# A change to a kernel

A Trainium2 kernel in Tile. Each change is traced through the code before it is run; then its result is given, and at the end why.

## The inputs

From the reference program:

~~~python
D_MODEL = 1024
BATCH = 1
SEQ = 2048
DEPTH = 1
DEC_BATCH = 8
DEC_SEQ = 4
PAST_LEN = 8192
PAGE_SIZE = 128
HEAD_DIM = 64
N_ATT_HEADS = 8
ATT_WIDTH = N_ATT_HEADS * HEAD_DIM
ATT_SCALE = HEAD_DIM ** -0.5
DILATED_GROUPS = ((128, 1), (512, 4), (2048, 16))
WINDOW_MAX = 2048
BAND_BLOCK = 128
ROPE_THETA = 10000.0
N_RET_HEADS = 4
RET_QK_DIM = 64
RET_V_DIM = 128
RET_QK_WIDTH = N_RET_HEADS * RET_QK_DIM
RET_V_WIDTH = N_RET_HEADS * RET_V_DIM
RET_CHUNK = 128
MIX_WIDTH = RET_V_WIDTH + ATT_WIDTH
IN_WIDTHS = (RET_QK_WIDTH, RET_QK_WIDTH, RET_V_WIDTH, RET_V_WIDTH, ATT_WIDTH, ATT_WIDTH, ATT_WIDTH)
IN_WIDTH = 2 * RET_QK_WIDTH + 2 * RET_V_WIDTH + 3 * ATT_WIDTH
D_FF = -(-8 * D_MODEL // (3 * 256)) * 256
N_MOD = 6
EPS = 1e-6
kernel_name = 'hymba_retention_dilated_attn_step'
_drawn_inputs = setup_inputs
def setup_inputs(seed: int = 0) -> dict:
    key = jax.random.key(seed)
    ks = jax.random.split(key, 18)
    buf = min(WINDOW_MAX, PAST_LEN)
    def nrm(k, shape, scale):
        return jax.random.normal(k, shape, jnp.float32) * scale
    return {
        'x_prompt': nrm(ks[0], (BATCH, SEQ, D_MODEL), 1.0),
        'x_sample': nrm(ks[1], (DEC_BATCH, DEC_SEQ, D_MODEL), 1.0),
        'cache_attn_k': nrm(ks[2], (DEPTH, DEC_BATCH, buf, N_ATT_HEADS, HEAD_DIM), 1.0),
        'cache_attn_v': nrm(ks[3], (DEPTH, DEC_BATCH, buf, N_ATT_HEADS, HEAD_DIM), 1.0),
        'state_ret': nrm(ks[4], (DEPTH, DEC_BATCH, N_RET_HEADS, RET_QK_DIM, RET_V_DIM), 1.0),
        'c_prompt': nrm(ks[5], (BATCH, D_MODEL), 1.0),
        'c_sample': nrm(ks[6], (DEC_BATCH, D_MODEL), 1.0),
        'w_ada': nrm(ks[7], (DEPTH, D_MODEL, N_MOD * D_MODEL), 0.5 * D_MODEL ** -0.5),
        'b_ada': nrm(ks[8], (DEPTH, N_MOD * D_MODEL), 0.02),
        'norm1_g': 1.0 + nrm(ks[9], (DEPTH, D_MODEL), 0.02),
        'w_in': nrm(ks[10], (DEPTH, D_MODEL, IN_WIDTH), D_MODEL ** -0.5),
        'w_out': nrm(ks[11], (DEPTH, MIX_WIDTH, D_MODEL), MIX_WIDTH ** -0.5),
        'norm2_g': 1.0 + nrm(ks[12], (DEPTH, D_MODEL), 0.02),
        'w_gate': nrm(ks[13], (DEPTH, D_MODEL, D_FF), D_MODEL ** -0.5),
        'w_up': nrm(ks[14], (DEPTH, D_MODEL, D_FF), D_MODEL ** -0.5),
        'w_down': nrm(ks[15], (DEPTH, D_FF, D_MODEL), D_FF ** -0.5),
        'final_g': 1.0 + nrm(ks[16], (D_MODEL,), 0.02),
    }
def setup_inputs(seed=0):
    import zlib
    import numpy as np
    out = dict(_drawn_inputs(seed))
    spreads = {}
    factors = {'cache_attn_k': 2.982, 'norm2_g': 8.0, 'final_g': 2.853}
    for name, (base, spread) in spreads.items():
        noise = np.random.default_rng([zlib.crc32(name.encode()), seed]).standard_normal(out[name].shape)
        drawn = base * np.exp(spread * noise) if base else spread * noise
        out[name] = jnp.asarray(drawn.astype(out[name].dtype))
    for name, factor in factors.items():
        out[name] = (out[name] * factor).astype(out[name].dtype)
    return out
~~~

## The kernel

This version passes the check below. Parts that the changes do not touch are left out, as marked.

~~~python
from contextlib import ExitStack
import concourse.bass as bass
import concourse.tile as tile
from concourse import mybir
from concourse._compat import with_exitstack
F32 = mybir.dt.float32
F32R = mybir.dt.float32r
AF = mybir.ActivationFunctionType
ALU = mybir.AluOpType
PSUM = bass.MemoryType.PSUM
DRAM = bass.MemoryType.DRAM
T, DM, NS, NB, NT4 = 2048, 1024, 32, 8, 4
HD, NAH, NRH, RV = 64, 8, 4, 128
DFF, NFF = 2816, 22
EPS = 1e-6
# ... lines 16 to 21 left out
def _constants():
# ... lines 23 to 31 left out
    def rot(pos):
        out = np.zeros((len(pos), 2, 3, 2, 32), f)
        for i, fr in enumerate((rfreq, afreq)):
            ang = pos.astype(f)[:, None] * fr[None, :]
            co, si = np.cos(ang.astype(np.float64)).astype(f), np.sin(ang.astype(np.float64)).astype(f)
            for v, s in enumerate((f(1.0), f(0.125))):
# ... lines 38 to 41 left out
    c["rot"] = rot(np.arange(T))
    spos = 8192 + np.arange(NS) % 4
# ... lines 44 to 81 left out
def hybrid_step(ctx: ExitStack, tc: tile.TileContext, i: dict, o: dict):
    nc = tc.nc
    pe, act, dve, pool, sp = nc.tensor, nc.scalar, nc.vector, nc.gpsimd, nc.sync
    def f32(ap):
        return ap.bitcast(F32)
    def rr(ap):
        return ap.bitcast(F32R)
    def dma(dst, src):
        sp.dma_start(f32(dst) if dst.dtype == F32R else dst, f32(src) if src.dtype == F32R else src)
    stores = [[], []]
    def later(dst, src):
        stores[1].append((dst, src))
# ... lines 94 to 101 left out
    def phase():
        s = ExitStack()
        def pools(name, bufs, space=None):
            uid[0] += 1
            kw = {"reuse_waits": "tile"} if space is None else {"space": space, "reuse_waits": "tile"}
            return s.enter_context(tc.tile_pool(name=f"{name}{uid[0]}", bufs=bufs, **kw))
        return s, pools
    const = ctx.enter_context(tc.tile_pool(name="const", bufs=1))
    dram = ctx.enter_context(tc.tile_pool(name="dram", bufs=1, space=DRAM))
    d_g = dram.tile([9, 2, DM], F32, name="d_g")
    d_qk = [[dram.tile([512, T], F32R, name=f"d_qk{a}{b}") for b in range(2)] for a in range(2)]
    d_v = dram.tile([T, NAH, 128], F32R, name="d_v")
    d_r = dram.tile([T, 1536], F32, name="d_r")
    d_mix = [dram.tile([1024, T], F32R, name=f"d_mix{a}") for a in range(2)]
    d_x1 = dram.tile([T, DM], F32, name="d_x1")
    d_h2 = [dram.tile([DM, T + NS], F32R, name=f"d_h2{a}") for a in range(2)]
    d_mx = [dram.tile([2, T], F32, name=f"d_mx{h}") for h in range(NAH)]
    d_den = [dram.tile([2, T], F32, name=f"d_den{h}") for h in range(NAH)]
    d_nm = [dram.tile([2, T], F32R, name=f"d_nm{h}") for h in range(NAH)]
    d_x1s = dram.tile([NS, DM], F32, name="d_x1s")
    d_zs = dram.tile([NS, 3072], F32, name="d_zs")
    ident = const.tile([128, 128], F32, name="ident")
    identr = const.tile([128, 128], F32R, name="identr")
    nhalf = const.tile([128, 4], F32, name="nhalf")
    zero = const.tile([128, 64], F32, name="zero")
    modA = [const.tile([128, 8, 9], F32, name=f"modA{n}") for n in range(2)]
    modB = [const.tile([128, 8, 9], F32, name=f"modB{n}") for n in range(2)]
# ... lines 129 to 131 left out
    def rstd_of(dst, ssum, n, tmp):
        dve.tensor_scalar(tmp, ssum, 1.0 / n, EPS, ALU.mult, ALU.add)
        w = dst.shape[-1]
        pool.tensor_tensor(dst, tmp, nhalf[0:dst.shape[0], 0:w], ALU.pow)
    def rotate(dst, src, tab, kind, tmp_pool, np_, name):
        t1 = tmp_pool.tile([np_, 512], F32, tag="rt1", name="rt1")
        t2 = tmp_pool.tile([np_, 512], F32, tag="rt2", name="rt2")
        if kind == 0:
# ... lines 140 to 142 left out
            dve.tensor_tensor(v(t1), v(src), cos.to_broadcast([np_, 2, 8, 32]), ALU.mult)
            dve.tensor_tensor(hv(t2, 0), hv(src, 1), nsin.to_broadcast([np_, 2, 4, 32]), ALU.mult)
            dve.tensor_tensor(hv(t2, 1), hv(src, 0), sin.to_broadcast([np_, 2, 4, 32]), ALU.mult)
        else:
            s = 1 if kind == 1 else 0
            cos, sin, nsin = (tab[:, 0, j, s].rearrange("p (o d) -> p o d", o=1) for j in range(3))
            v = lambda a: a.rearrange("p (g d) -> p g d", d=32)
            hv = lambda a, k: a.rearrange("p (g k d) -> p g k d", k=2, d=32)[:, :, k, :]
            dve.tensor_tensor(v(t1), v(src), cos.to_broadcast([np_, 16, 32]), ALU.mult)
            dve.tensor_tensor(hv(t2, 0), hv(src, 1), nsin.to_broadcast([np_, 8, 32]), ALU.mult)
            dve.tensor_tensor(hv(t2, 1), hv(src, 0), sin.to_broadcast([np_, 8, 32]), ALU.mult)
        pool.tensor_tensor(dst, t1, t2, ALU.add)
    def ada_put(seg, half, v):
        ks = slice(4 * half, 4 * half + 4)
        which = seg // 3
        if seg in (0, 3):
            dve.tensor_copy(modB[which][:, ks], v)
        else:
            g = ng[which][:, ks].rearrange("p (k o) -> p k o", o=1)
            dve.scalar_tensor_tensor(modA[which][:, ks], v, 1.0, g.to_broadcast([128, 4, 9]), ALU.add, ALU.mult)
# ... lines 163 to 177 stand in the diff
            stg = P("stg", 2)
            psz = P("psz", 4, PSUM)
            pst = P("pst", 4, PSUM)
# ... lines 181 to 189 stand in the diff
            adar = []
            for n in range(4):
                for q in range(4):
                    t = hT.tile([128, 2, 512], F32, tag="hh" if q % 2 == 0 else "hl", name="adar")
# ... lines 194 to 203 stand in the diff
            jobs = [(hf, c) for hf in range(2) for c in range(6)]
            pieces = [(j, p) for j in range(len(jobs)) for p in range(8)]
            raws, whls = {}, {}
            nload, nsplit = [0], [0]
            def load_next():
                if nload[0] < len(pieces):
                    j, p = pieces[nload[0]]
                    nload[0] += 1
                    n = jobs[j][1]
                    t = wraw.tile([128, 512], F32, tag="raw", name="raw")
                    dma(t, i["w_in"][0, p * 128:(p + 1) * 128, n * 512:(n + 1) * 512])
                    raws[j, p] = t
            def split_next(eng=None):
                if nsplit[0] < len(pieces):
                    j, p = pieces[nsplit[0]]
                    nsplit[0] += 1
                    if p == 0:
                        whls[j] = [whl.tile([128, 8, 512], F32R, tag=f"w{a}", name=f"w{a}") for a in range(2)]
                    hi, lo = whls[j]
                    t = raws.pop((j, p))
                    act.copy(hi[:, p], t)
                    (eng or pool).tensor_tensor(lo[:, p], t, f32(hi[:, p]), ALU.subtract)
            def ada_chunk(n):
                ps = psz.tile([128, 512], F32, tag="z", name="adaps")
# ... lines 228 to 255 stand in the diff
                    pt = pst.tile([128, 512], F32, tag="T", name="xT")
                    for k in range(4):
                        pe.transpose(pt[:, k * 128:(k + 1) * 128], xn[:, (4 * g + k) * 128:(4 * g + k + 1) * 128], ident)
                    for k in range(4):
# ... lines 260 to 290 stand in the diff
                act.copy(hi, z)
                pool.tensor_tensor(lo, z, f32(hi), ALU.subtract)
                return t, which, hi, lo
            def qk_T(t, which, hi, lo):
                for a, s in enumerate((hi, lo)):
                    pt = pst.tile([128, 512], F32, tag="T", name="qkT")
                    for k in range(4):
                        pe.transpose(rr(pt[:, k * 128:(k + 1) * 128]), s[:, k * 128:(k + 1) * 128], identr)
                    g = stg.tile([128, 4, 128], F32R, tag=f"g{a}", name=f"g{a}")
                    (act.copy if a == 0 else dve.tensor_copy)(g, pt.rearrange("p (k n) -> p k n", k=4))
                    later(d_qk[which][a][:, t * 128:(t + 1) * 128].rearrange("(k p) n -> p k n", p=128), g)
            def gemm(t, c, j):
                hi, lo = whls[j]
                hh, hl = hTs[t]
                ps = psz.tile([128, 512], F32, tag="z", name="z")
# ... lines 306 to 311 left out
            def evac(t, c, ps):
                r0 = t * 128
                if c in (0, 3, 4):
                    tab = tabs.pop((t, c))
                if c == 0:
                    z = zp.tile([128, 512], F32, tag="z", name="zq")
                    rotate(z, ps, tab, 0, rp, 128, "r")
                    later(d_r[r0:r0 + 128, 0:512], z)
                elif c == 1:
                    z = zp.tile([128, 512], F32, tag="z", name="zv")
                    act.copy(z, ps)
                    later(d_r[r0:r0 + 128, 512:1024], z)
                elif c == 2:
                    z = zp.tile([128, 512], F32, tag="z", name="zg")
                    act.activation(z, ps, AF.Silu)
                    later(d_r[r0:r0 + 128, 1024:1536], z)
                elif c in (3, 4):
                    z = zp.tile([128, 512], F32, tag="z", name="zqk")
# ... lines 330 to 333 left out
                else:
                    z = zp.tile([128, 512], F32, tag="z", name="zav")
# ... lines 336 to 340 left out
                    pool.tensor_tensor(v[:, :, 0:64], zv, f32(v[:, :, 64:128]), ALU.subtract)
# ... lines 342 to 348 left out
            def sample_chunk(c, j):
                hi, lo = whls[j]
                ps = psz.tile([128, 512], F32, tag="z", name="zsps")
                for w_i, w in enumerate((hi, lo)):
                    for k in range(8):
                        pe.matmul(ps[0:64, :], hsT[:, k, :], w[:, k, :], start=(w_i == 0 and k == 0),
                                  stop=(w_i == 1 and k == 7))
                s = zp.tile([128, 512], F32, tag="z", name="zs")[0:NS]
                act.copy(s, ps[32:64, :])
                dve.tensor_tensor(s, ps[0:32, :], s, ALU.add)
                if c in (0, 3, 4):
                    rotate(s, s, rots[:, 1 if c else 0].rearrange("p (o a) v d -> p o a v d", o=1), max(0, c - 2), rp, NS, "s")
                elif c == 2:
                    act.activation(s, s, AF.Silu)
                if c >= 4:
                    later(o[("new_k_sample", "new_v_sample")[c - 4]][0].rearrange("b t h d -> (b t) (h d)"), s)
                later(d_zs[:, c * 512:(c + 1) * 512], s)
            act.activation(cin, cin, AF.Silu)
            pc = pst.tile([128, 512], F32, tag="T", name="cT")
            pcv = pc[:, 0:72].rearrange("p (k c) -> p k c", c=9)
            for k in range(8):
                pe.transpose(pcv[:, k, :], cin[:, k * 128:(k + 1) * 128], ident[0:9, 0:9])
            act.copy(csT, pcv)
# ... lines 372 to 397 stand in the diff
                    t = hf * 8 + s
                    load_next()
# ... lines 400 to 433 stand in the diff
                qk_T(*pend.pop(0))
            settle()
    def attention():
        st, P = phase()
        with st:
            one = P("ao", 1)
            qkp = P("aqk", 3)
            mp = P("am", 2)
            jk = P("aj", 2)
            pp = P("ap", 2)
            ptp = P("apt", 4)
            yp = P("ay", 2)
            fin = P("afin", 3)
            rbp = P("arb", 4)
# ... lines 448 to 454 left out
            k2s = [one.tile([128, T], F32R, name=f"k2{a}") for a in range(3)]
# ... lines 456 to 459 left out
            def load_qk(h):
                d = H[h] = {}
                ks = qkp.tile([128, T], F32R, tag="k", name="kst")
                qh = qkp.tile([128, T], F32R, tag="qh", name="qhh")
                ql = qkp.tile([128, T], F32R, tag="ql", name="qll")
# ... lines 465 to 485 left out
            for b in range(4):
                for j in range(2):
                    groups.append([unit(4, b, 2 * j + e) for e in range(2)])
                for j in range(2):
                    groups.append([unit(1, 4 * b + 2 * j + e) for e in range(2)])
            NG = len(groups)
            def row_max(h, gi):
# ... lines 493 to 496 left out
                for step, t0, prev, _, _, mc in groups[gi]:
# ... lines 498 to 505 left out
                    todo.append((s, n, mc, off))
                junk = jk.tile([128, 512], F32, tag="j", name="junk")
                for s, n, mc, off in todo:
                    dve.tensor_tensor_reduce(out=junk[:, off - n:off], in0=s, in1=mask[:, 256 - n:256], scale=1.0, scalar=-3.0e38,
                                             op0=ALU.add, op1=ALU.max, accum_out=d["m"][:, mc:mc + 1])
# ... lines 511 to 525 left out
            def stats2(h):
# ... lines 527 to 532 left out
                dve.scalar_tensor_tensor(n[:, 1], r[:, 0], -1.0, f32(n[:, 0]), ALU.mult, ALU.subtract)
# ... lines 534 to 538 left out
            def weights(h, gi):
# ... lines 540 to 544 left out
                if len(set(ns)) == 1:
                    m_ = mk[:, 0:ns[0]].rearrange("p (o n) -> p o n", o=1).to_broadcast([128, len(ns), ns[0]])
# ... lines 547 to 549 left out
                for x, (step, t0, _, nxt, kt, _) in enumerate(groups[gi]):
# ... lines 551 to 567 left out
                (dve if gi in DV else pool).tensor_tensor(lo[:, 0:off], p[:, 0:off], f32(hi[:, 0:off]), ALU.subtract)
                return h, gi, hi, lo
            ACC = {}
            def values(h, gi, hi, lo):
                d = H[h]
                if gi == 0:
                    d["y"] = yp.tile([66, T], F32, tag="y", name="y")
# ... lines 575 to 579 left out
                for j, (step, t0, _, nxt, kt, _) in enumerate(groups[gi]):
                    n = 256 if nxt else 128
                    for e in range(n // 128):
                        q0 = t0 + 128 * step * e
                        cs = slice(off + 128 * e, off + 128 * e + 128)
                        if step == 16:
                            todo.append(("d", slice(128 * j, 128 * j + 128), step, kt, cs))
                        else:
                            todo.append((q0 // 512, q0 % 512 // (128 if step == 1 else 1), step, kt, cs))
                    off += n
                for x, (b, oc, step, kt, cs) in enumerate(todo):
                    v = {16: v16, 1: v1s[h % 2], 4: v4s[h % 2]}[step]
                    if b not in ACC:
                        ACC[b] = pA.tile([128, 512], F32, tag="A", name="acc")
                        first = True
                    else:
                        first = x == 0 and gi < 4
# ... lines 597 to 600 left out
                    elif step == 4:
# ... lines 602 to 607 left out
                    pe.matmul(o_[0:66], v[:, kt, 64:130], ph, start=first, stop=False)
                    pe.matmul(o_[0:64], v[:, kt, 0:64], ph, start=False, stop=False)
                    pe.matmul(o_[0:66], v[:, kt, 64:130], pl, start=False, stop=last)
                if gi < 4:
                    ov = d["y"].rearrange("p (u r) -> p r u", r=16)[:, 4 * gi:4 * gi + 4]
                    act.copy(ov, ACC.pop("d")[0:66].rearrange("p (r u) -> p r u", r=4))
                elif (gi - 4) % 4 == 3:
                    s = slice(512 * bank, 512 * bank + 512)
                    y = d["y"][:, s].rearrange("p (i r) -> p r i", r=4)
                    dve.tensor_tensor(y, ACC.pop(bank)[0:66].rearrange("p (r i) -> p r i", r=4), y, ALU.add)
# ... lines 618 to 632 left out
            def load_rb(h, q):
                rb = H[h]["rb", q] = rbp.tile([64, 512], F32, tag="rb", name="rb")
                dma(rb, d_den[h][1:2, 512 * q:512 * q + 512].to_broadcast([64, 512]))
# ... lines 636 to 641 left out
            def finish2(h, bank):
                s = slice(512 * bank, 512 * bank + 512)
                rb = H[h].pop(("rb", bank))
# ... lines 645 to 647 left out
                dve.tensor_tensor(lo, rb, f32(hi), ALU.subtract)
                r0 = 512 + h * 64
                for a, t in enumerate((hi, lo)):
                    later(d_mix[a][r0:r0 + 64, s], t)
                if bank == 3:
                    H.pop(h)
            load_qk(0)
            dma(mask, i["k_mask"])
            junk = jk.tile([128, 512], F32, tag="j", name="junk")[:, 0:256]
            dma(junk, i["k_maskt"])
            for a in range(2):
                v = junk if a == 0 else junk.rearrange("p (e i r) -> p e r i", r=4, i=32)
# ... lines 660 to 662 left out
            for a in range(3):
                dve.tensor_scalar(k2s[a][64:66], zero[64:66, 0:1].to_broadcast([2, T]), 1.0, None, ALU.add)
            for t in [v16] + v1s + v4s:
                pool.tensor_scalar(t[:, :, 128:130], zero[:, 0:32].rearrange("p (b d) -> p b d", d=2), 1.0, None, ALU.add)
# ... lines 667 to 675 left out
            for n in range(A0, NAH * NG + LAG + 18):
                tick()
                h, s = divmod(n, NG)
                if 0 <= h < NAH:
                    q.append(weights(h, s))
                    if s == 0 and h + 2 < NAH:
                        load_qk(h + 2)
                for ha in range(1, NAH):
# ... lines 684 to 687 left out
                    for x, f in enumerate((stats1, stats1w, None, stats1r, None, stats2, stats2w, None, stats2r)):
                        if f and sa == AN + x:
                            f(ha)
                for f in due.pop(n, []):
                    f()
                if q and (len(q) > LAG or h == NAH):
                    a = q.pop(0)
                    f = values(*a)
                    if f and f[1] == 3:
                        for x, g in ((1, den1), (3, den1r), (5, den2), (6, den2w), (8, den2r)):
                            due.setdefault(n + x, []).append(lambda h=a[0], g=g: g(h))
                        for b in range(4):
                            due.setdefault(n + 10 + b, []).append(lambda h=a[0], b=b: finish1(h, b))
                            due.setdefault(n + 11 + b, []).append(lambda h=a[0], b=b: finish2(h, b))
# ... lines 702 to 708 left out
    def mixing():
        st, P = phase()
        with st:
# ... lines 712 to 739 left out
            def rk(c):
                d = S[c]
                kz = d["kz"] = wk.tile([128, 256], F32, tag="kz", name="kz")
                pool.tensor_tensor(kz.rearrange("p (h d) -> p h d", d=64), d["z"][:, 256:512].rearrange("p (h d) -> p h d", d=64),
                                   xz.rearrange("p (h o) -> p h o", o=1).to_broadcast([128, 4, 64]), ALU.mult)
            def r1(c):
                d = S[c]
                z = d["z"]
                pt = pT.tile([128, 512], F32, tag="T", name="rT")
# ... lines 749 to 765 left out
            def r3(c):
# ... lines 767 to 779 left out
                for h in range(4):
                    act.activation(y[:, h], op[:, h], AF.Square, accum_out=st4[:, 0, h:h + 1])
                pool.tensor_scalar(st4[:, 1], st4[:, 0], 1.0 / RV, EPS, ALU.mult, ALU.add)
                pool.tensor_tensor(st4[:, 2], st4[:, 1], nhalf, ALU.pow)
                for h in range(4):
# ... lines 785 to 787 left out
                    if c:
                        dve.scalar_tensor_tensor(r, r, _gpow(h, 128), u, ALU.mult, ALU.add)
# ... lines 790 to 794 left out
            def r4(c):
                d = S.pop(c)
                pt = pT.tile([128, 512], F32, tag="T", name="ryT")
# ... lines 798 to 803 left out
                dve.tensor_tensor(lo, v, f32(hi), ALU.subtract)
                for a, s in enumerate((hi, lo)):
# ... lines 806 to 809 left out
            def ada_load():
                if apieces:
                    n, q = apieces.pop(0)
                    t = arp.tile([128, 2, 512], F32, tag="r", name="ar")
                    dma(t, i["w_ada"][0, q * 256:(q + 1) * 256, n * 512:(n + 1) * 512].rearrange("(k p) n -> p k n", p=128))
                    if q == 0:
                        b = A[n] = amod.tile([9, 512], F32, tag="b", name="ab")
                        dma(b, i["b_ada"][:, n * 512:(n + 1) * 512].to_broadcast([9, 512]))
                    araw.append((n, q, t))
            def ada_split():
                if araw:
                    n, q, t = araw.pop(0)
# ... lines 822 to 824 left out
                    pool.tensor_tensor(lo[:, 0], t[:, 0], f32(hi[:, 0]), ALU.subtract)
                    dve.tensor_tensor(lo[:, 1], t[:, 1], f32(hi[:, 1]), ALU.subtract)
                    A.setdefault("q", []).append((n, q, hi, lo))
            def ada_mm():
                if not A.get("q"):
                    return
                n, q, hi, lo = A["q"].pop(0)
                if q == 0:
                    A["ps"] = pD.tile([128, 512], F32, tag="d", name="adaps")
# ... lines 834 to 837 left out
                if q == 3:
                    m = amod.tile([9, 512], F32, tag="m", name="am")
                    act.copy(m, ps[32:41, :])
                    dve.tensor_tensor(m, ps[0:9, :], m, ALU.add)
                    dve.tensor_tensor(m, m, A.pop(n), ALU.add)
                    if n // 2 in (2, 5):
                        later(d_g[:, n // 6, 512 * (n % 2):512 * (n % 2) + 512], m)
                    else:
                        A["T"] = (n, m)
            def ada_T():
                if "T" not in A:
                    return
                n, m = A.pop("T")
                pt = pT.tile([128, 512], F32, tag="T", name="adaT")
# ... lines 852 to 870 left out
            zs = one.tile([NS, 2560], F32, name="zs")
            def sa1():
                pt = pT.tile([128, 512], F32, tag="T", name="sqT")
# ... lines 874 to 878 left out
                dve.tensor_tensor(kn[1], kv_, f32(kn[0]), ALU.subtract)
                for k in range(4):
                    for e in range(2):
# ... lines 882 to 884 left out
                        dve.tensor_tensor(qb[1][ps, k, :, 2 * k + e, :], src, f32(qb[0][ps, k, :, 2 * k + e, :]), ALU.subtract)
            def sr1():
                pool.tensor_tensor(qx.rearrange("p (h d) -> p h d", d=64), zs[:, 0:256].rearrange("p (h d) -> p h d", d=64),
                                   sx[:, 0].rearrange("p (h o) -> p h o", o=1).to_broadcast([32, 4, 64]), ALU.mult)
            def sr2():
                pt = pT.tile([128, 512], F32, tag="T", name="srT")
# ... lines 891 to 913 left out
            def sr5():
# ... lines 915 to 917 left out
                for h in range(4):
                    act.activation(ys[:, h * 128:(h + 1) * 128], pt[0:32, h * 128:(h + 1) * 128], AF.Square,
                                   accum_out=st4s[:, 0, h:h + 1])
                pool.tensor_scalar(st4s[:, 1], st4s[:, 0], 1.0 / RV, EPS, ALU.mult, ALU.add)
                pool.tensor_tensor(st4s[:, 2], st4s[:, 1], nhalf[0:32], ALU.pow)
# ... lines 923 to 926 left out
            def sr6():
                pt = pT.tile([128, 512], F32, tag="T", name="syT")
# ... lines 929 to 932 left out
                dve.tensor_tensor(mixs[:, 0:4, 32:64], v, f32(mixs[:, 0:4, 0:32]), ALU.subtract)
            KZ = {}
            def sk(b):
                k = KZ[b] = swk.tile([32, 4, 64], F32, tag="kzb", name="kzb")
                pool.tensor_tensor(k, zs[:, 256:512].rearrange("p (h d) -> p h d", d=64),
                                   sx[:, 1 + b].rearrange("p (h o) -> p h o", o=1).to_broadcast([32, 4, 64]), ALU.mult)
            def su(b):
                k = KZ.pop(b)
# ... lines 941 to 944 left out
                for h in range(4):
                    pr, off = h // 2, 64 * (h % 2)
                    r = st0[off:off + 64, b, pr, :]
                    dve.scalar_tensor_tensor(r, r, _gpow(h, 4), pu[off:off + 64, pr * 256 + 2 * off:pr * 256 + 2 * off + 128], ALU.mult,
                                             ALU.add)
# ... lines 950 to 953 left out
            def load_kv(which, x):
# ... lines 955 to 957 left out
                t = raw[which, x] = kvp.tile([128, 512], F32, tag=which, name=f"s{which}")
                f = i[f"cache_attn_{which}"][0, b].rearrange("s h d -> s (h d)")
# ... lines 960 to 963 left out
                if which == "v" and n == 0:
                    vn = raw["n", b] = vnp.tile([4, 512], F32, tag="vn", name="vn")
                    dma(vn, d_zs[4 * b:4 * b + 4, 2560:3072])
            def k_T(x):
                k = raw.pop(("k", x))
                pt = pT.tile([128, 512], F32, tag="T", name="skT")
# ... lines 970 to 975 left out
                dve.tensor_tensor(kl, v, f32(kh), ALU.subtract)
                KT[x] = (kh, kl)
            def scores(x):
                b, n = divmod(x, 7)
                kh, kl = KT.pop(x)
                if n == 0:
                    B[b] = dict(S=swk.tile([32, 900], F32, tag="S", name="sS"), m=smr.tile([32, 4], F32, tag="m", name="sm"))
                if n in (0, 4):
                    B[b]["ps"] = pS.tile([128, 512], F32, tag="s", name="sps")
# ... lines 985 to 987 left out
                if n == 6:
                    parts.append((kn[0], kn[1], slice(4 * b, 4 * b + 4), slice(384, 388)))
                for y, (h_, l_, ks, os) in enumerate(parts):
                    for j in range(4):
                        for pi, (qa, ka) in enumerate(((0, h_), (0, l_), (1, h_))):
# ... lines 993 to 995 left out
                if n in (3, 6):
                    hf = n // 4
                    w = 388 if hf else 512
                    dve.tensor_tensor_reduce(out=d["S"][:, 512 * hf:512 * hf + w], in0=ps[0:32, 0:w],
                                             in1=smask[:, 512 * hf:512 * hf + w], scale=1.0, scalar=-3.0e38, op0=ALU.add,
                                             op1=ALU.max, accum_out=d["m"][:, hf:hf + 1])
                if n == 6:
# ... lines 1003 to 1005 left out
                    act.activation(S_, S_, AF.Exp, bias=m[:, 0:1], accum_out=m[:, 2:3])
                    dve.reciprocal(m[:, 3:4], m[:, 2:3])
            def weights_T(b):
                S_ = B[b]["S"]
                pt = pT.tile([128, 512], F32, tag="T", name="sPT")
# ... lines 1011 to 1017 left out
                dve.tensor_tensor(PT[:, 0:7, 32:64], pv, f32(PT[:, 0:7, 0:32]), ALU.subtract)
                dve.tensor_tensor(PT[0:4, 7, 32:64], pt[0:4, 224:256], f32(PT[0:4, 7, 0:32]), ALU.subtract)
            def v_split(x):
                b, n = divmod(x, 7)
                v = raw.pop(("v", x))
# ... lines 1023 to 1025 left out
                pool.tensor_tensor(vl, v, f32(vh), ALU.subtract)
                VH[x] = (vh, vl)
                if n == 0:
                    vn = raw.pop(("n", b))
# ... lines 1030 to 1032 left out
                    pool.tensor_tensor(vnl, vn, f32(vnh), ALU.subtract)
                    VH["n", b] = (vnh, vnl)
            def values(x):
# ... lines 1036 to 1040 left out
                for a, v in enumerate(VH.pop(x)):
                    pe.matmul(po[0:64], d["PT"][:, n, :], v, start=(n == 0 and a == 0), stop=False)
                if n == 6:
                    for a, v in enumerate(VH.pop(("n", b))):
# ... lines 1045 to 1047 left out
                    dve.tensor_tensor(t, po[0:32], t, ALU.add)
                    dve.scalar_tensor_tensor(t, t, d["m"][:, 3:4], sblk, ALU.mult, ALU.mult)
            def gather(b):
                t = B.pop(b)["t"]
                py = pT.tile([128, 512], F32, tag="T", name="sY")
# ... lines 1053 to 1056 left out
                dve.tensor_tensor(mixs[:, 4:8, 32 + 4 * b:36 + 4 * b], v, f32(mixs[:, 4:8, 4 * b:4 * b + 4]), ALU.subtract)
# ... lines 1058 to 1073 left out
            zb = zero[:, 0:1].to_broadcast([128, 1024])
# ... lines 1075 to 1080 left out
            act.copy(cs2.rearrange("p k c -> p (k c)"), zero[:, 0:1].to_broadcast([128, 336]))
            act.copy(cs2[:, :, 0:9], csT)
            dve.tensor_tensor(cs2[:, :, 32:41], csT, f32(cs2[:, :, 0:9]), ALU.subtract)
# ... lines 1084 to 1089 left out
            for s in range(NP + VL + 3):
# ... lines 1091 to 1114 left out
                elif p == 1 and c < 16:
# ... lines 1116 to 1118 left out
                elif p == 2 and 0 <= c - 1 < 16:
# ... lines 1120 to 1132 left out
                if s >= 2 and side:
                    f = side.pop(0)
                    if f:
                        f()
            while araw or A.get("q") or "T" in A:
# ... lines 1138 to 1142 left out
    CH = [(0, 256), (256, 384), (640, 384)]
    def phase_out(h2):
        st, P = phase()
        with st:
            one = P("oo", 1)
            mx = P("omx", 2)
            xp = P("ox", 2)
            x1p = P("ox1", 2)
            xnp = P("oxn", 2)
# ... lines 1152 to 1155 left out
            pst = P("opt", 4, PSUM)
            w = [one.tile([128, 8, DM], F32R, name=f"wo{a}") for a in range(2)]
            g1 = one.tile([128, DM], F32, name="g1b")
# ... lines 1159 to 1164 left out
            def load_x(t):
                x = Xs[t] = xp.tile([128, DM], F32, tag="x", name="ox")
                dma(x, i["x_prompt"][0, t * 128:(t + 1) * 128, :])
            load(0)
            for k in range(8):
                t = (xp, x1p, xnp)[k % 3].tile([128, DM], F32, tag=("x", "x1", "xn")[k % 3], name="wor")
                dma(t, i["w_out"][0, k * 128:(k + 1) * 128, :])
                act.copy(w[0][:, k], t)
                dve.tensor_tensor(w[1][:, k], t, f32(w[0][:, k]), ALU.subtract)
            dma(g1, d_g[0:1, 0, :].to_broadcast([128, DM]))
            def stage1(t):
                m = L.pop(t)
# ... lines 1177 to 1193 left out
            def stage1e(t, pss):
                x = Xs.pop(t)
                x1 = x1p.tile([128, DM], F32, tag="x1", name="x1")
                s3 = smo.tile([128, 4], F32, tag="s3", name="os3")
                xn = Xn[t] = xnp.tile([128, DM], F32, tag="xn", name="oxn")
# ... lines 1199 to 1208 left out
            def stage2(t):
                xn = Xn.pop(t)
                h = h_p.tile([128, 8, 128], F32, tag="h", name="oh")
                for g in range(2):
                    pt = pst.tile([128, 512], F32, tag="T", name="oT")
# ... lines 1214 to 1233 left out
            SM = {}
            def sample1():
# ... lines 1236 to 1239 left out
                xs = xp.tile([128, DM], F32, tag="x", name="oxs")[0:NS]
# ... lines 1241 to 1252 left out
                xn = SM["xn"] = one.tile([NS, DM], F32, name="oxns")
                s3 = smo.tile([128, 4], F32, tag="s3", name="os3")
# ... lines 1255 to 1257 left out
            def sample2():
                xn = SM["xn"]
                pt = pst.tile([128, 512], F32, tag="T", name="oTs")
# ... lines 1261 to 1296 left out
    def phase_ff(h2):
        st, P = phase()
        with st:
# ... lines 1300 to 1364 left out
            def gate_up(n, c):
# ... lines 1366 to 1370 left out
                c0, np_ = CH[c]
# ... lines 1372 to 1421 left out
            X = {"as": one.tile([NS, DM], F32, name="fas")}
# ... lines 1423 to 1434 left out
            def pre(hf, t):
                x = X.pop((hf, t))
                if t < 8:
                    a, g, np_ = accs[t], g2, 128
                else:
                    a, g, np_ = X["as"], X["g2s"], NS
# ... lines 1441 to 1463 left out
            def fin_rms(hf, t):
                x = TM[hf, t]
                np_ = 128 if t < 8 else NS
                a = accs[t] if t < 8 else X["as"]
                s3 = smf.tile([128, 3], F32, tag="s3", name="fs3")[0:np_]
# ... lines 1469 to 1472 left out
            def fin_out(hf, t):
                x = TM.pop((hf, t))
                np_ = 128 if t < 8 else NS
# ... lines 1476 to 1537 left out
        st, P = phase()
# ... lines 1539 to 1553 left out
def kernel(**inputs):
# ... lines 1555 to 1559 left out
    def give(key, a):
        a = np.ascontiguousarray(a)
        arrays[f"in_{key}"] = a
        ins[key] = nc.dram_tensor(f"in_{key}", a.shape, mybir.dt.from_np(a.dtype), kind="ExternalInput").ap()
# ... lines 1564 to 1573 left out
~~~

## The check

Each version is built for the chip and then run in the instruction-level simulator with its race detector on. The run must end, and the outputs must be finite and agree with the reference within bounds. A version can fail by a data race, a semaphore race, a deadlock, NaN or inf, wrong values, a read of memory that it has not written, or a refusal by the build. The simulator fills memory that was never written with NaN and refuses most reads of bytes that still belong to an earlier tile. Tile gives a tile its slot at its first write; tiles of one tag take their slots in the order in which the code first writes them, while other ready work may be reordered; a deadlock over slots is found when the kernel is built.

## Change 1, to the kernel above

~~~diff
--- before.py
+++ after.py
@@ -163,15 +163,16 @@
     def phase_in():
         st, P = phase()
         with st:
-            wraw = P("wraw", 4)
+            wraw = P("wraw", 3)
             whl = P("whl", 2)
             hT = P("hT", 8)
             xp = P("xp", 2)
             tp = P("tp", 2)
-            sm = P("sm", 4)
+            sm = P("sm", 6)
             one = P("one", 1)
             rp = P("rp", 1)
             xnp = P("xnp", 2)
+            jk = P("jk", 1)
             rotp = P("rotp", 3)
             zp = P("zp", 3)
             zhp = P("zhp", 2)
@@ -181,9 +182,15 @@
             rots = one.tile([NS, 2, 3, 2, 32], F32, name="rots")
             cin = xp.tile([128, DM], F32, tag="x", name="cin")[0:9]
             hsT = one.tile([128, 8, 64], F32R, name="hsT")
-            mods = one.tile([9, 512], F32, name="mods")
-            bada = xnp.tile([128, 2, 512], F32, tag="xn", name="bada")[0:9]
-            bada2 = xnp.tile([128, 2, 512], F32, tag="xn", name="bada2")[0:9]
+            bada = []
+            def load_bada(n):
+                t = zp.tile([128, 512], F32, tag="z", name="bada")[0:9]
+                dma(t, i["b_ada"][:, n * 512:(n + 1) * 512].to_broadcast([9, 512]))
+                bada.append(t)
+            xts, xns, s3s, hTs = {}, {}, {}, {}
+            def load_x(t):
+                xts[t] = xp.tile([128, DM], F32, tag="x", name="x")
+                dma(xts[t], i["x_prompt"][0, t * 128:(t + 1) * 128, :])
             dma(cin[0:1, :], i["c_prompt"])
             dma(cin[1:9, :], i["c_sample"])
             dma(ident, i["k_ident"])
@@ -194,10 +201,12 @@
                     dma(t, i["w_ada"][0, q * 256:(q + 1) * 256, n * 512:(n + 1) * 512].rearrange("(k p) n -> p k n", p=128))
                     adar.append(t)
                 if n == 0:
-                    for b_, t_ in enumerate((bada, bada2)):
-                        dma(t_, i["b_ada"][:, b_ * 1024:(b_ + 1) * 1024].rearrange("o (k n) -> o k n", k=2).to_broadcast([9, 2, 512]))
+                    for b_ in range(3):
+                        load_bada(b_)
                     for m in range(2):
                         dma(ng[m], i[f"norm{m + 1}_g"][0].rearrange("(k p) -> p k", p=128))
+                if n == 0:
+                    load_x(0)
             dve.memset(nhalf, -0.5)
             dve.memset(zero, 0.0)
             dve.tensor_copy(identr, ident)
@@ -228,28 +237,25 @@
                 for k in range(8):
                     pe.matmul(ps[0:9, :], csT[:, k, :], adar[4 * n + k // 2][:, k % 2], start=(k == 0), stop=(k == 7))
                 seg = n // 2
-                m = mods
-                dve.tensor_tensor(m, ps[0:9, :], (bada, bada2)[seg][:, n % 2], ALU.add)
+                m = bada.pop(0)
+                dve.tensor_tensor(m, ps[0:9, :], m, ALU.add)
                 pt = pst.tile([128, 512], F32, tag="T", name="adaT")
                 v = pt[:, 0:36].rearrange("p (k c) -> p k c", c=9)
                 for k in range(4):
                     pe.transpose(v[:, k, :], m[:, k * 128:(k + 1) * 128], ident[0:9, 0:9])
                 ada_put(seg, n % 2, v)
-            xts = {}
-            def load_x(t):
-                xts[t] = xp.tile([128, DM], F32, tag="x", name="x")
-                dma(xts[t], i["x_prompt"][0, t * 128:(t + 1) * 128, :])
-            hTs = {}
-            xns = {}
-            def norm1a(t):
-                x = xts.pop(t)
-                xn = xnp.tile([128, DM], F32, tag="xn", name="xn")
-                s3 = sm.tile([128, 3], F32, tag="s3", name="s3")
-                act.activation(xn, x, AF.Square, accum_out=s3[:, 0:1])
-                rstd_of(s3[:, 2:3], s3[:, 0:1], DM, s3[:, 1:2])
-                dve.tensor_scalar(xn, x, s3[:, 2:3], None, ALU.mult)
-                xns[t] = xn
-            def norm1b(t):
+            def sumsq(x, key, np_):
+                s3 = s3s[key] = sm.tile([128, 3], F32, tag="s3", name="s3")[0:np_]
+                junk = jk.tile([128, DM], F32, tag="j", name="junk")[0:np_]
+                act.activation(junk, x, AF.Square, accum_out=s3[:, 0:1])
+                pool.tensor_scalar(s3[:, 1:2], s3[:, 0:1], 1.0 / DM, EPS, ALU.mult, ALU.add)
+                pool.tensor_tensor(s3[:, 2:3], s3[:, 1:2], nhalf[0:np_, 0:1], ALU.pow)
+            def norm_a(t):
+                sumsq(xts[t], t, 128)
+            def norm_x(t):
+                xn = xns[t] = xnp.tile([128, DM], F32, tag="xn", name="xn")
+                dve.tensor_scalar(xn, xts.pop(t), s3s.pop(t)[:, 2:3], None, ALU.mult)
+            def norm_b(t):
                 xn = xns.pop(t)
                 h = tp.tile([128, 8, 128], F32, tag="h", name="h")
                 for g in range(2):
@@ -260,31 +266,36 @@
                         kk = 4 * g + k
                         dve.tensor_scalar(h[:, kk], pt[:, k * 128:(k + 1) * 128], modA[0][:, kk, 0:1], modB[0][:, kk, 0:1],
                                           ALU.mult, ALU.add)
+                return t, h
+            def norm_h(t, h):
                 hh = hT.tile([128, 8, 128], F32R, tag="hh", name="hh")
                 hl = hT.tile([128, 8, 128], F32R, tag="hl", name="hl")
                 act.copy(hh, h)
                 pool.tensor_tensor(hl, h, f32(hh), ALU.subtract)
                 hTs[t] = (hh, hl)
-            def norm_sample(x, hilo_hi, hilo_lo, which, ppool):
-                s3 = sm.tile([128, 3], F32, tag="s3", name="s3")
-                xsn = xnp.tile([128, DM], F32, tag="xn", name="xsn")[0:NS]
-                act.activation(xsn, x, AF.Square, accum_out=s3[0:NS, 0:1])
-                rstd_of(s3[0:NS, 2:3], s3[0:NS, 0:1], DM, s3[0:NS, 1:2])
-                dve.tensor_scalar(xsn, x, s3[0:NS, 2:3], None, ALU.mult)
-                pt = ppool.tile([128, 512], F32, tag="T", name="xsT")
+            XS = {}
+            def load_xs():
+                XS["x"] = xp.tile([128, DM], F32, tag="x", name="xs")[0:NS]
+                dma(XS["x"], i["x_sample"].rearrange("b t d -> (b t) d"))
+            def xs_x():
+                XS["n"] = xnp.tile([128, DM], F32, tag="xn", name="xsn")[0:NS]
+                dve.tensor_scalar(XS["n"], XS["x"], s3s.pop("s")[:, 2:3], None, ALU.mult)
+            def xs_b():
+                xsn = XS["n"]
+                pt = pst.tile([128, 512], F32, tag="T", name="xsT")
                 v = pt[:, 0:256].rearrange("p (k b t) -> p k b t", k=8, t=4)
                 for k in range(8):
                     pe.transpose(pt[:, k * 32:(k + 1) * 32], xsn[:, k * 128:(k + 1) * 128], ident[0:NS, 0:NS])
                 t = tp.tile([128, 8, 128], F32, tag="h", name="hs")
                 tv = t[:, 0:2, :].rearrange("p a (b t) -> p (a b) t", t=4).rearrange("p (k b) t -> p k b t", k=8)
                 for b in range(NB):
-                    a_ = modA[which][:, :, 1 + b:2 + b].to_broadcast([128, 8, 4])
-                    b_ = modB[which][:, :, 1 + b:2 + b].to_broadcast([128, 8, 4])
+                    a_ = modA[0][:, :, 1 + b:2 + b].to_broadcast([128, 8, 4])
+                    b_ = modB[0][:, :, 1 + b:2 + b].to_broadcast([128, 8, 4])
                     dve.tensor_tensor(tv[:, :, b], v[:, :, b], a_, ALU.mult)
                     dve.tensor_tensor(tv[:, :, b], tv[:, :, b], b_, ALU.add)
                 tf = t[:, 0:2, :].rearrange("p a n -> p (a n)").rearrange("p (k n) -> p k n", k=8)
-                act.copy(hilo_hi, tf)
-                dve.tensor_tensor(hilo_lo, tf, f32(hilo_hi), ALU.subtract)
+                act.copy(hsT[:, :, 0:32], tf)
+                dve.tensor_tensor(hsT[:, :, 32:64], tf, f32(hsT[:, :, 0:32]), ALU.subtract)
             def qk_out(t, which, z):
                 hi = zhp.tile([128, 512], F32R, tag="zhi", name="zhi")
                 lo = zhp.tile([128, 512], F32R, tag="zlo", name="zlo")
@@ -372,26 +383,32 @@
             vst = []
             for a in range(2):
                 vst.append(one.tile([128, NAH, 128], F32R, name=f"vst{a}"))
-            load_x(0)
-            for p in range(3):
+            for p in range(2):
                 load_next()
             for n in range(4):
                 ada_chunk(n)
                 if n == 0:
+                    load_bada(3)
+                    norm_a(0)
                     load_x(1)
+                elif n == 1:
+                    norm_a(1)
+                    norm_x(0)
+                    load_x(2)
                 if n:
                     for p in range(2 + (n > 1)):
                         load_next()
                         split_next(dve)
-            norm1a(0)
-            norm1a(1)
-            norm1b(0)
-            load_x(2)
+            norm_h(*norm_b(0))
+            norm_a(2)
+            norm_x(1)
             dma(rots, i["k_rots"])
-            norm1b(1)
-            norm1a(2)
             load_x(3)
             load_tab(0, 0)
+            norm_h(*norm_b(1))
+            norm_x(2)
+            norm_a(3)
+            load_x(4)
             pend = []
             for j, (hf, c) in enumerate(jobs):
                 for s in range(8):
@@ -400,34 +417,37 @@
                     tn, cn = (t + 1, c) if s < 7 else (hf * 8, c + 1) if c < 5 else (8, 0)
                     if cn in (0, 3, 4) and not (hf == 1 and c == 5 and s == 7):
                         load_tab(tn, cn)
-                    if hf == 0 and c == 0:
-                        if s + 3 < 8:
-                            norm1a(s + 3)
-                        if s + 4 < 8:
-                            load_x(s + 4)
-                        if s + 2 < 8:
-                            norm1b(s + 2)
+                    m = {(0, 0): s + 2, (0, 4): s, (0, 5): s + 8}.get((hf, c))
+                    end = 8 if c == 0 else 16
+                    first = hf == 0 and c == 0
+                    nb = None
+                    if m is not None:
+                        if m + 2 < end and (c != 4 or s >= 6):
+                            norm_a(m + 2)
+                        if m + 1 < end and (c != 4 or s >= 7):
+                            norm_x(m + 1)
+                        if m + 3 < end and (c != 4 or s >= 5):
+                            load_x(m + 3)
+                    if first and s == 5:
+                        load_xs()
+                        sumsq(XS["x"], "s", NS)
+                    if first and s == 6:
+                        xs_x()
                     split_next(dve if c == 0 else None)
+                    if m is not None and m < end and c != 4:
+                        nb = norm_b(m)
+                    if first and s == 7:
+                        xs_b()
                     ps = gemm(t, c, j)
+                    if nb:
+                        norm_h(*nb)
                     if len(pend) > 1 or pend and c == 5:
                         qk_T(*pend.pop(0))
                     e = evac(t, c, ps)
                     if e:
                         pend.append(e)
-                    if hf == 0 and (c == 4 and s >= 5 or c == 5 and s < 5):
-                        load_x(s + 3 if c == 4 else 11 + s)
-                    if hf == 0 and c == 4 and s == 7:
-                        norm1a(8)
-                    if hf == 0 and c == 5:
-                        if s < 7:
-                            norm1a(9 + s)
-                        norm1b(8 + s)
                     tick()
                 if hf == 0:
-                    if c == 0:
-                        xs = xp.tile([128, DM], F32, tag="x", name="xs")[0:NS]
-                        dma(xs, i["x_sample"].rearrange("b t d -> (b t) d"))
-                        norm_sample(xs, hsT[:, :, 0:32], hsT[:, :, 32:64], 0, pst)
                     sample_chunk(c, j)
                 whls.pop(j)
             while pend:
~~~

### Trace

1. Hunks in diff order.
- Pools: `wraw` 4→3, `sm` 4→6, new `jk` with 1 buffer.
- Setup: `mods` and the two `xnp` bias tiles go. `load_bada` takes `zp` tag `z`; `load_x` and the dicts move up.
- Loads: three `load_bada` calls, then `load_x(0)` inside the `n == 0` trip.
- `ada_chunk`: adds in place into the popped bias tile.
- Norm code: split into `sumsq`, `norm_a`, `norm_x`, `norm_b`, `norm_h`. The sample path becomes `load_xs`, `xs_x`, `xs_b`. Tags are `x`, `xn`, `s3`, `j`, `h`, `hh`/`hl`, `T`.
- Prologue: two raw pieces preloaded instead of three; norms interleaved with the ada chunks.
- Main loop: new schedule keyed by `m`.

2. Space. `raw` is 512 × 4 = 2048 B, so one slot fewer gives −2048. `mods` gives −2048, since fewer partitions still reserve the column bytes. `junk` is 1024 × 4 = +4096. Two more `s3` slots of 12 B add a few dozen bytes even with padding to 32 B. The net is almost nothing. The full total cannot be formed, because several tiles are in left-out lines. No PSUM pool changes.

3. Bias tiles. Does chunk n still read its own slice? The old index was `seg * 1024 + (n % 2) * 512` with `seg = n // 2`, which is n·512. The new one is `b_ada[:, n * 512:(n + 1) * 512]`, and `bada.pop(0)` follows load order 0, 1, 2, 3. Tag `z` has 3 slots: biases 0–2 fill them, and bias 3 is loaded after `ada_chunk(0)`, whose transposes are the last readers of bias 0. The first `z` evacuation tiles come after all four chunks. The DVE add has one PSUM input, `ps[0:9, :]`, and one SBUF input, both at partition 0, with SBUF output, so the one-PSUM-input limit on VectorE that the Trainium skill's PSUM page states is met.

4. Tag `x`, 2 slots. First writes are cin, x0, x1, x2, x3, x4, and so on. x1 needs cin gone: the `pcv` transposes, its last readers, stand before the chunk loop. x2 is loaded after `norm_x(0)`, x3 after `norm_x(1)`, x4 after `norm_x(2)`. In job (0,0), s=0 gives m=2: `norm_a(4)`, `norm_x(3)`, `load_x(5)`, which takes x3's slot. At s=2, m=4: `norm_a(6)`, `norm_x(5)`, `load_x(7)`. At s=3, m=5: `norm_a(7)`, `norm_x(6)`, and 8 < 8 stops the load. At s=4: `norm_x(7)`. At s=5 `load_xs` takes x6's freed slot. Every release is written before the reuse, so code order itself is a feasible schedule for this tag.

5. Second half of `x`. In (0,4), m=s and end=16. At s=5 x8 is loaded. At s=6 `norm_a(8)` runs and x9 is loaded. At s=7: `norm_a(9)`, `norm_x(8)`, x10 loaded into x8's slot. In (0,5), s=0 gives m=8: `norm_a(10)`, `norm_x(9)`, x11, `norm_b(8)`. At s=4, x15 is loaded. At s=5: `norm_a(15)`, `norm_x(14)`. At s=6: `norm_x(15)`, `norm_b(14)`. At s=7: `norm_b(15)`. Tiles 8–15 each get one load, sum, scale and transpose. For hf=1 `.get` gives None, so no dictionary key is popped twice.

6. Tag `xn`, 2 slots, formerly shared with the biases. xn0 comes after chunk 1, `norm_b(0)` precedes `norm_x(1)`, and `norm_b(1)` precedes `norm_x(2)`. At s=0, `norm_x(3)` comes before `norm_b(2)`, so xn2 and xn3 are live: exactly two. At s=1, xn4 takes xn2's slot after its transposes. xn7 is read by `norm_b(7)` at s=5, and xsn is written at s=6. Two are never exceeded.

7. Can `hh`/`hl` overwrite a tile still in use? Each tag has 8 slots, and the ada weights put 4 × 2 = 8 tiles in each. hh(0) is written only after all four chunks. In (0,5) s=0, hh(8) needs hh(0), whose last reader is `gemm(0, 5)`; `if nb: norm_h(*nb)` comes after `ps = gemm(t, c, j)`, so the reader is already recorded. The same holds up to s=7. For the first half, hh(2) is made at s=0 and first needed at s=2; hh(7) is made at s=5 and needed at s=7. hh(0) and hh(1) come from the prologue. Tag `h` has 2 slots and one tile pending at a time, with `xs_b` at s=7 after `norm_h(7)`. This is ordered.

8. Raw pieces with 3 slots. The prologue loads 2; trips n=1, 2, 3 do 2, 3 and 3 load-then-split pairs. That is 10 loaded, 8 split, so job 0's weights are complete before its first gemm. Each later step loads to 3 outstanding, then splits one. The last load is piece 95, and the counters guard the end. Job 2's `w` tiles reuse job 0's slots after `sample_chunk(0)`, the last reader. No cycle appears.

9. Statistics. `nhalf` is set by `dve.memset(nhalf, -0.5)` before `norm_a(0)`. The pool chain touches SBUF only: `tensor_scalar` writes column 1, then `pow` writes column 2. The Trainium skill warns that Pool cores are not ordered against each other across partitions; here each partition reads its own value, and Tile makes the `pow` wait for the `tensor_scalar`. At most three or so `s3` tiles are live against 6 slots. `junk` has one slot and no reader; its successive writers are all Activation instructions, with Tile tracking the reuse. Nothing reads stale bytes.

10. Modulation and samples. `modB[0]` and `modA[0]` are complete after chunks 0–3, before `norm_b(0)`. `ng` is loaded before chunk 2 reads it. For samples: load and sum at s=5, scale at s=6, transpose and `hsT` at s=7, then `sample_chunk(0)` reads all 64 columns: 0–31 from the copy, 32–63 from the subtraction. `XS["x"]` and `s3s["s"]` both span 32 partitions, matching `nhalf[0:np_, 0:1]`.

11. The riskiest access is hh(8) landing in hh(0)'s slot; the placement of `norm_h` after `gemm` closes it. `xn` at two live tiles also fits. The arithmetic is unchanged. Remaining doubt is the small space growth and the hidden lines. The forecast is that the version should pass.

Verdict before the run: it passes the check (chance of passing: 88 in 100).

### Result

The version passed the check.

## Why change 1 passed

A near version deadlocked:

~~~text
DeadlockException: Deadlock detected!
Tile raw_760 (needed by I-761, InstDMACopy from kernel.py::90) is waiting for a slot of tag 'raw' (without tag= or offset=, a tile's tag is its name) of pool 'wraw1' (bufs=3); all of that tag's slots are held by raw_556, raw_627, raw_696.
If the tiles on a line above must be live at the same time, raise bufs= for their tag or give some of them another tag.
  line 1590, in kernel: with tile.TileContext(nc) as tc:
~~~

From that version to this one:

~~~diff
--- before.py
+++ after.py
@@ -384,5 +384,5 @@
             for a in range(2):
                 vst.append(one.tile([128, NAH, 128], F32R, name=f"vst{a}"))
-            for p in range(3):
+            for p in range(2):
                 load_next()
             for n in range(4):
~~~

The tightest place was tag `raw`, cut to 3 slots by `P("wraw", 3)`. In each pair `load_next()` is written before the `split_next` that frees the oldest piece, so in code order one more piece than the standing backlog must fit.

With `for p in range(2):` the backlog is 2. Trips n = 1, 2, 3 run 2 + 3 + 3 = 8 load-and-split pairs, giving 10 loaded and 8 split. The next load makes 3 live, which is exactly the slots.

With `range(3)` the backlog is 3 from trip n = 1 on, so in code order each load of a pair asks for a fourth; the main loop starts at 11 loaded and 8 split. The message shows this: `raw_760` waits while `raw_556`, `raw_627`, `raw_696` hold all three slots of `wraw1` (bufs=3). The ids lie about 70 apart, so the stuck load is likely in the main loop rather than the prologue. If so, the prologue's loads, which also asked for a fourth, got slots because a split was scheduled ahead of them. Which other wait closes the cycle is not named.

In the earlier passing kernel the same three preloads were covered by `P("wraw", 4)`. The safe count, from the message and the code: in code order, pieces live at a load, that one included, should not exceed the tag's slots; beyond that the build depends on a split being scheduled ahead of the load.

The trace in hindsight. The forecast was right. Step 8 decided it: 10 loaded, 8 split, three outstanding after each load, against three slots. Step 11 called hh(8) in hh(0)'s slot the riskiest access; the near run instead broke at `raw`, whose count step 8 had already closed with no slot to spare. The pass settles, for the build and simulator, the doubts over space growth and left-out lines in steps 2 and 11. Step 2 rested partly on left-out tiles. The chip was not run.

To carry over. When a change cuts a pool's slots in a loop that loads ahead before it consumes, recount the preloads plus the one new load written before the next release, and compare that with the slots.
